# A change to a kernel

A Trainium2 kernel in Tile. Each change is traced through the code before it is run; then its result is given, and at the end why.

## The inputs

From the reference program:

~~~python
D_MODEL = 1024
BATCH = 1
SEQ = 256
DEPTH = 1
CHUNK = 64
MIX_WIDTH = D_MODEL
CONV_WIDTH = MIX_WIDTH // 2
CONV_KSIZE = 31
RW_WIDTH = MIX_WIDTH - CONV_WIDTH
RW_HEAD_DIM = 64
RW_HEADS = RW_WIDTH // RW_HEAD_DIM
LORA_W = 64
LORA_A = 64
LORA_G = 128
RW_PROJ = 3 * RW_WIDTH + LORA_W + LORA_A + LORA_G
IN_PROJ = 2 * CONV_WIDTH + RW_PROJ
PEER_HEADS = 8
PEER_NKEYS = 128
PEER_TOPK = 16
PEER_QDIM = 256
PEER_N_EXPERTS = PEER_NKEYS * PEER_NKEYS
PEER_TOKEN_BLOCK = 128
ALPHA = (2.0 * DEPTH) ** 0.25
BETA = (8.0 * DEPTH) ** -0.25
LN_EPS = 1e-5
GN_EPS = 64e-5
MEM_LEN = 256
HEAD_DIM = 64
EPS = 1e-6
CONV_CH = D_MODEL // 4
MOBA_WIDTH = D_MODEL // 2
N_MOBA_HEADS = MOBA_WIDTH // HEAD_DIM
GLA_WIDTH = D_MODEL // 4
N_GLA_HEADS = 4
GLA_DV = GLA_WIDTH // N_GLA_HEADS
GLA_DK = GLA_DV // 2
GLA_KEY_WIDTH = N_GLA_HEADS * GLA_DK
GLA_GATE_RANK = 16
GLA_GATE_NORMALIZER = 16.0
GLA_CHUNK = 64
MOBA_BLOCK = 256
MOBA_TOPK = 3
MOBA_QCHUNK = 32
CONV_K = 3
N_XATTN_HEADS = 4
def setup_inputs(seed=0):
    out = dict(first_inputs(seed))
    for name, value in second_inputs(seed + 1).items():
        if name != "x":
            out[name + "_2"] = value
    return out
def setup_inputs(seed=0):
    import zlib
    import numpy as np
    out = dict(_drawn_inputs(seed))
    spreads = {}
    factors = {'cond_b': 3.762,
     'conv_b': 6.8,
     'conv_ln_g': 8.0,
     'conv_ln_b': 8.0,
     'rw_w2': 8.0,
     'rw_a0': 8.0,
     'rw_kk': 8.0,
     'rw_ka': 7.241,
     'rw_rk': 3.635,
     'rw_lnx_g': 8.0,
     'rw_lnx_b': 8.0,
     'sc_conv_b_2': 6.086,
     'gla_b_gate_2': 8.0,
     'gla_norm_g_2': 3.992,
     'norm_xattn_g_2': 8.0,
     'norm_mem_g_2': 7.272,
     'ffn_conv_b_2': 23.459,
     'norm_ffn_g_2': 8.0}
    for name, (base, spread) in spreads.items():
        noise = np.random.default_rng([zlib.crc32(name.encode()), seed]).standard_normal(out[name].shape)
        drawn = base * np.exp(spread * noise) if base else spread * noise
        out[name] = __import__('jax').numpy.asarray(drawn.astype(out[name].dtype))
    for name, factor in factors.items():
        out[name] = (out[name] * factor).astype(out[name].dtype)
    return out
~~~

## The kernel

This version passes the check below. Parts that the changes do not touch are left out, as marked.

~~~python
import math
from contextlib import ExitStack
import numpy as np
import concourse.bass as bass
import concourse.tile as tile
from concourse import mybir
from concourse._compat import with_exitstack
F32 = mybir.dt.float32
F32R = mybir.dt.float32r
BF16 = mybir.dt.bfloat16
F16 = mybir.dt.float16
U32 = mybir.dt.uint32
AF = mybir.ActivationFunctionType
OP = mybir.AluOpType
AX = mybir.AxisListType
P = 128
T = 256
D = 1024
KC = 8
ALPHA = 2.0 ** 0.25
LN_EPS = 1e-5
GN_EPS = 64e-5
EPS = 1e-6
RES_EPS = LN_EPS / ALPHA**2
NEXP = 128
NFF = 2752
NZA = 74
NTK = 18
W2_ORDER = (0, 4, 1, 5, 2, 6, 3, 7, 24, 19, 18, 8, 9, 10, 11, 20, 21, 22, 23, 14, 15, 16, 17, 12, 13)
WO2_ORDER = (6, 7, 2, 3, 4, 5, 0, 1)
COLS = [
    ("c", 8), ("cond_b", 48), ("mu_shift", 14), ("conv_w", 124), ("conv_b", 4), ("conv_ln_g", 4),
    ("conv_ln_b", 4), ("rw_a0", 4), ("rw_kk", 4), ("rw_ka", 4), ("rw_rk", 4), ("rw_lnx_g", 4),
    ("rw_lnx_b", 4), ("ln1_g", 8), ("ln1_b", 8), ("ln2_g", 8), ("ln2_b", 8),
    ("norm_mix_g_2", 8), ("norm_xattn_g_2", 8), ("norm_mem_g_2", 8), ("norm_ffn_g_2", 8),
# ... lines 36 to 43 left out
NCOL = _o
C64 = -math.exp(-0.5)
def _consts():
    i = np.arange(P)
    parts = {}
    parts["ident"] = np.eye(P)
    parts["ones"] = np.ones((P, P))
    parts["bones"] = (i[:, None] // 64 == i[None, :] // 64) * 1.0
    mid = (i[:, None] < 64) * 1.0
    inc = (i[:, None] <= i[None, :]) * 1.0
    tri = np.concatenate([-mid, inc - mid, mid], 1)
    parts["tri_w"] = tri * np.float32(C64)
    parts["tri_g"] = tri / 16.0
    parts["msk"] = np.concatenate([i[:, None] < i[None, :], i[:, None] <= i[None, :]], 1) * 1.0
    parts["hblk"] = (i[:, None] // 32 == np.arange(T)[None, :] // 64) * 1.0
    lv = []
    for n in (1, 2, 4, 8, 16, 32, 64):
        a, b = i[:, None], i[None, :]
        lv.append((a // (2 * n) == b // (2 * n)) & (b % (2 * n) >= n) & (a % (2 * n) < n))
    parts["lvl"] = np.concatenate(lv, 1) * 1.0
    parts["eps"] = np.broadcast_to(np.array([LN_EPS, GN_EPS, EPS, RES_EPS])[None, :], (P, 4))
    parts["iota"] = np.broadcast_to(i[None, :], (P, P)) * 1.0
    parts["iota16"] = np.broadcast_to(np.arange(16)[None, :], (P, 16)) * 1.0
    tt = np.concatenate([i, i + P])
    rel = np.arange(T)[None, :] - tt[:, None]
    rel = np.where(rel <= 0, rel, -1.0e9)
    parts["rel"] = np.concatenate([rel[:P, :P], rel[P:]], 1)
    group = {"ident": 0, "ones": 0, "bones": 0, "eps": 0, "tri_w": 1, "msk": 1, "lvl": 1, "iota": 2, "iota16": 2}
    off, arrs = {}, ([], [], [], [])
    for k, v in parts.items():
        w = group.get(k, 3)
        off[k] = (w, sum(a.shape[1] for a in arrs[w]), v.shape[1])
        arrs[w].append(v.astype(np.float32))
    return off, [np.ascontiguousarray(np.concatenate(a, 1)) for a in arrs]
CONST_OFF, CONST = _consts()
def _col(v):
    v = np.asarray(v).reshape(-1)
    return v.reshape(-1, P).T
def _blocks(w):
    k, n = w.shape
    return np.ascontiguousarray(w.reshape(k // P, P, n // P, P).transpose(2, 1, 0, 3).reshape(n // P, P, k))
def _host(i):
    i = {k: np.asarray(v) for k, v in i.items()}
    a = {}
    a["xT"] = np.ascontiguousarray(i["x"][0].T.reshape(KC, P, T).transpose(1, 0, 2))
    a["memT"] = np.ascontiguousarray(i["mem_2"][0].T.reshape(KC, P, T).transpose(1, 0, 2))
    a["c_row"] = np.ascontiguousarray(np.broadcast_to(i["c"], (P, D)))
    fcw, fcb = i["ffn_conv_w_2"][0], i["ffn_conv_b_2"][0]
    order = np.concatenate([np.arange(0, 21 * P), np.arange(NFF, NFF + 21 * P), np.arange(21 * P, NFF), np.arange(NFF + 21 * P, 2 * NFF)])
    src = {
        "conv_w": i["conv_w"].reshape(31, 4, P).transpose(1, 0, 2).reshape(-1),
        "sc_conv_w_2": i["sc_conv_w_2"][0].reshape(3, 2, P).transpose(1, 0, 2).reshape(-1),
        "gla_norm_g_2": np.concatenate([i["gla_norm_g_2"][0], i["gla_norm_g_2"][0]]),
        "ffn_conv_w_2": fcw[:, order].reshape(3, 43, P).transpose(1, 0, 2).reshape(-1),
        "ffn_conv_b_2": fcb[order],
    }
    a["cols"] = np.ascontiguousarray(np.concatenate([_col(src.get(n, i[n])) for n, _ in COLS], 1))
    a["consts0"], a["consts1"], a["consts2"], a["consts3"] = CONST
    pairs = [j for b in range(8) for j in (b, 8 + b)] + list(range(16, 48))
    a["cond"] = i["cond_w"].T.reshape(48, P, D)[pairs].transpose(1, 0, 2)
    w = i["w_in"]
    wr = w[:, 1024:]
    cv = [_blocks(w[:, n * P : (n + 1) * P]) for b in (2, 3, 0) for n in (4 + b, b)]
    head = np.concatenate([wr[:, 1536:], wr[:, 512:1024], w[:, 5 * P : 6 * P], w[:, P : 2 * P]], 1)
    a["w_in"] = np.concatenate([head.reshape(KC, P, D), _blocks(wr[:, :512]), _blocks(wr[:, 1024:1536])] + cv, 0)
    a["w2"] = np.concatenate([i["rw_w2"], i["rw_w0"][None, :]], 0)
    a["a2"] = np.ascontiguousarray(i["rw_a2"])
    a["g2"] = np.ascontiguousarray(i["rw_g2"])
# ... lines 112 to 126 left out
    wd = i["ffn_w_down_2"][0]
    a["w_down"] = np.concatenate([wd, wd[21 * P:]], 0).reshape(22, P, D)
    return {k: np.ascontiguousarray(v) for k, v in a.items()}
def r3(ap, b):
    return ap.rearrange("p (b t) -> p b t", b=b)
@with_exitstack
def body(ctx: ExitStack, tc: tile.TileContext, A: dict, out: bass.AP):
    nc = tc.nc
    pe, act, dve, pool, sp = nc.tensor, nc.scalar, nc.vector, nc.gpsimd, nc.sync
    cp = ctx.enter_context(tc.tile_pool(name="cp", bufs=1))
    wp = ctx.enter_context(tc.tile_pool(name="wp", bufs=1))
    pp = ctx.enter_context(tc.tile_pool(name="pp", bufs=8, space=bass.MemoryType.PSUM))
    def bank(name="bk"):
        return pp.tile([P, 512], F32, tag="bk", name=name)
    cols = cp.tile([P, NCOL], F32, name="cols")
    cst = [cp.tile(CONST[0].shape, F32, name="cst0"), None, cp.tile(CONST[2].shape, F32, name="cst2"), None]
    def col(name, j=0, n=1):
        o = COL0[name] + j
        return cols[:, o : o + n]
    def con(name):
        w, o, n = CONST_OFF[name]
        return cst[w][:, o : o + n]
    xres = cp.tile([P, KC, T], F32, name="xres")
# ... lines 150 to 153 left out
    ident, ones, bones = con("ident"), con("ones"), con("bones")
    mod = cp.tile([P, 48], F32, name="mod")
    omu = cp.tile([P, 14], F32, name="omu")
    def wraw(src):
        t = wp.tile([P, D], F32, tag="wraw", name="wraw", bufs=3)
        sp.dma_start(t, src)
        return t
    def wsplit(raw, sub=None):
        hi = wp.tile([P, D], F32R, tag="whi", name="whi", bufs=3)
        lo = wp.tile([P, D], F32R, tag="wlo", name="wlo", bufs=3)
        act.activation(hi, raw, AF.Copy)
        (sub or dve).tensor_tensor(lo, raw, hi, op=OP.subtract)
        return hi, lo
    def wload(src, sub=None):
        return wsplit(wraw(src), sub)
    def mm3(wh, wl, job):
        for k, (o, ahi, alo, first, last) in enumerate(job):
            w = wh[:, k * P : (k + 1) * P]
            pe.matmul(o, w, ahi, start=first, stop=False)
            pe.matmul(o, w, alo, start=False, stop=False)
        for k, (o, ahi, alo, first, last) in enumerate(job):
            pe.matmul(o, wl[:, k * P : (k + 1) * P], ahi, start=False, stop=last)
# ... lines 176 to 185 left out
    def ahead():
        key = next(seq)
        if key:
            n, j = key
            cur.append((key, wload(A[n][j], pool if j % 2 and (n == "wq" or n == "u" and j < 2 * NTK) else dve)))
    def take(key):
        got, w = cur.pop(0)
        assert got == key, (got, key)
        return w
    def project(n, j, o, ahi, alo):
        mm3(*take((n, j)), [(o, ahi[:, k], alo[:, k], k == 0, k == KC - 1) for k in range(KC)])
        ahead()
    def kjob(acc, ahi, alo, first, last):
        return [(accv(acc, b), ahi, alo, first and b % 2 == 0, last and b % 2 == 1) for b in range(KC)]
    def project_k(n, j, acc, ahi, alo, first, last):
        mm3(*take((n, j)), kjob(acc, ahi, alo, first, last))
        ahead()
    def accv(acc, b):
        return acc[b // 2][:, (b % 2) * T : (b % 2) * T + T]
    def rms_split(x3, gname, hi, lo, sq, b):
        g = col(gname, b)
        act.activation(hi[:, b], x3[:, b], AF.Copy, scale=g)
        dve.scalar_tensor_tensor(lo[:, b], x3[:, b], g, hi[:, b], op0=OP.mult, op1=OP.subtract)
        act.activation(sq[:, b], x3[:, b], AF.Square)
    def rms_scale(sq, rs):
        ps = bank()
        colsum(ps[:, :T], ones, sq, KC)
        rsqrt_(rs, ps[:, :T], 1.0 / D, EPS)
    def evac(dst, ps, rs):
        dve.tensor_tensor(dst, ps, rs, op=OP.mult)
    def hs(h):
        return slice((h % 2) * 64, (h % 2) * 64 + 64)
    def asplit(hi, lo, x):
        act.activation(hi, x, AF.Copy)
        dve.tensor_tensor(lo, x, hi, op=OP.subtract)
    def bc(ap, n):
        return ap[:, None, :].to_broadcast([P, n, ap.shape[-1]])
    EPSC = {LN_EPS: 0, GN_EPS: 1, EPS: 2, RES_EPS: 3}
    def rsqrt_(o, src, scale, eps):
        e = con("eps")[:, EPSC[eps] : EPSC[eps] + 1] if eps else 0.0
        act.activation(o, src, AF.Ln, scale=scale, bias=e)
        act.activation(o, o, AF.Exp, scale=-0.5)
    def colsum(o, lhs, x3, n):
        for b in range(n):
            pe.matmul(o, lhs, x3[:, b], start=b == 0, stop=b == n - 1)
    def layer_norm(pl, x3, xc, sq, n, nm, eps=LN_EPS):
        ps = bank()
        colsum(ps[:, :T], ones, x3, n)
        mean = pl.tile([P, T], F32, tag="ln_mean", name=f"mean_{nm}")
        act.activation(mean, ps[:, :T], AF.Copy, scale=1.0 / (n * P))
        ps2 = bank()
        for b in range(n):
            dve.tensor_tensor(xc[:, b], x3[:, b], mean, op=OP.subtract)
            act.activation(sq[:, b], xc[:, b], AF.Square)
            pe.matmul(ps2[:, :T], ones, sq[:, b], start=b == 0, stop=b == n - 1)
        rstd = pl.tile([P, T], F32, tag="ln_rstd", name=f"rstd_{nm}")
        rsqrt_(rstd, ps2[:, :T], 1.0 / (n * P), eps)
        return rstd
    def modmul(w, b, c_row, junk):
        dve.scalar_tensor_tensor(junk, w, 1.0, c_row, op0=OP.mult, op1=OP.mult, accum_out=mod[:, b : b + 1])
    def modblk(b, c_row, junk):
        modmul(wraw(A["cond"][:, b]), b, c_row, junk)
    def modfin(b0, n, one):
        m = mod[:, b0 : b0 + n]
        if one:
            dve.scalar_tensor_tensor(m, m, 1.0, col("cond_b", b0, n), op0=OP.add, op1=OP.add)
        else:
            dve.tensor_tensor(m, m, col("cond_b", b0, n), op=OP.add)
    dr = ctx.enter_context(tc.tile_pool(name="dr", bufs=1, space=bass.MemoryType.DRAM))
    xk_d = dr.tile([P, 2, T], F32, name="xk_d")
    xv_d = dr.tile([P, 2, T], F32, name="xv_d")
    c0 = ExitStack()
    ph0 = c0.enter_context(tc.tile_pool(name="ph0", bufs=1))
    with ExitStack() as c1:
        pa = c1.enter_context(tc.tile_pool(name="pa", bufs=1))
        def tl(shape, name, tag=None, dt=F32, bufs=1):
            return (ph0 if tag in ("X3", "X4") else pa).tile(shape, dt, tag=tag or name, name=name, bufs=bufs)
        c_row = tl([P, D], "c_row")
        sp.dma_start(c_row, A["c_row"])
        act.activation(c_row, c_row, AF.Silu)
        junk = tl([P, D], "junk", dt=BF16)
        cw4 = tl([P, 4, D], "cw", "AR")
        pair, raws = [], []
        def pair_load():
            k = len(pair)
            src = A["cond"][:, 2 * k : 2 * k + 2]
            if k < 4:
# ... lines 273 to 288 left out
        for _ in range(KC):
# ... lines 290 to 297 left out
        def keep_warm(n):
            ps = bank("warm")
            for _ in range(n):
                pe.matmul(ps, zw[:, 0:P], zw, start=True, stop=True)
# ... lines 302 to 309 left out
        ps = bank()
# ... lines 311 to 314 left out
        ps = bank()
# ... lines 316 to 325 left out
        def mods(b):
            modmul(pair[b][0], b, c_row, junk)
            modmul(pair[b][1], 8 + b, c_row, junk)
            modfin(b, 1, False)
            modfin(8 + b, 1, True)
        mods(0)
        for b in range(KC):
            dve.tensor_tensor(xc[:, b], xc[:, b], rstd, op=OP.mult)
            act.activation(xc[:, b], xc[:, b], AF.Identity, scale=mod[:, 8 + b : 9 + b], bias=mod[:, b : b + 1])
            for k, (o, x, _, first, last) in enumerate(kjob(acc, xc[:, b], None, b == 0, b == KC - 1)):
                pe.matmul(o, raws[b][:, k * P : (k + 1) * P], x, start=first, stop=last)
            if b + 1 < KC:
                mods(b + 1)
            asplit(ahi[:, b], alo[:, b], xc[:, b])
        pool.tensor_scalar(omu, col("mu_shift", 0, 14), -1.0, 1.0, op0=OP.mult, op1=OP.add)
        sp.dma_start(w2, A["w2"])
        sp.dma_start(a2[64:P, :], A["a2"])
        ahead()
        ahead()
        sp.dma_start(cst[1], A["consts1"])
        sp.dma_start(g2, A["g2"])
        sp.dma_start(cst[2], A["consts2"])
        ug = tl([P, 4, 30 + T], "ug")
        yc = tl([P, 4, T], "yc")
        pool.memset(ug[:, :, 0:30], 0.0)
        taps = []
        def proj(blk):
            ps = bank()
            project("w_in", blk, ps[:, :T], ahi, alo)
            return ps[:, :T]
        def conv_in(b, gate, val):
            sgt = tl([P, T], "sgt")
            act.activation(sgt, gate(), AF.Sigmoid)
            dve.tensor_tensor(ug[:, b, 30:], val(), sgt, op=OP.mult)
            taps.extend((b, j) for j in range(31))
        def conv(n, on_dve=False):
            for _ in range(min(n, len(taps))):
                b, j = taps.pop(0)
                w, u = col("conv_w", b * 31 + j), ug[:, b, j : j + T]
                if j == 0:
                    act.activation(yc[:, b], u, AF.Identity, scale=w, bias=col("conv_b", b))
                elif on_dve:
                    dve.scalar_tensor_tensor(yc[:, b], u, w, yc[:, b], op0=OP.mult, op1=OP.add)
                else:
                    tp = tl([P, T], "tp", bufs=2)
                    act.activation(tp, u, AF.Copy, scale=w)
                    pool.tensor_tensor(yc[:, b], yc[:, b], tp, op=OP.add)
        def shifted(ps, mu_j, dst):
            act.activation(dst, ps, AF.Copy, scale=omu[:, mu_j : mu_j + 1])
            dve.scalar_tensor_tensor(dst[:, 1:], ps[:, : T - 1], col("mu_shift", mu_j), dst[:, 1:], op0=OP.mult, op1=OP.add)
        X1 = tl([P, 2, 4, T], "X1")
        X2 = tl([P, 2, 4, T], "X2")
        X3 = tl([P, 2, 4, T], "X3", "X3")
# ... lines 379 to 387 left out
        vT = tl([P, 4, T], "vT")
# ... lines 389 to 393 left out
        AR = tl([P, 2, 4, 2, 2, P], "AR")
        for pr in range(2):
            pool.memset(AR[64 - pr * 64 : P - pr * 64, pr], 0.0)
        def c2(t3):
            return t3.rearrange("p h (c t) -> p h c t", c=2)
        def bsum(x3):
            o = [bank(), bank()]
            for j in range(2):
                pe.matmul(o[j], bones, x3[:, 2 * j : 2 * j + 2], start=True, stop=True)
            return o
        R0, V0 = 8, 12
# ... lines 405 to 415 left out
            ps = bank()
            pe.matmul(ps, th[:, tb * P : (tb + 1) * P], w2, start=True, stop=True)
            act.activation(sg[:, tb], ps, AF.Sigmoid)
        conv(2)
        shifted(proj(R0 + 1), 1, rT[:, 1])
        for hp in range(4):
            ps = bank()
            pe.matmul(ps[:, :T], a2[:, hp * P : (hp + 1) * P], wdad, start=True, stop=True)
            act.activation(aT[:, hp], ps[:, :T], AF.Sigmoid, bias=col("rw_a0", hp))
        conv(2)
        shifted(proj(R0 + 2), 2, rT[:, 2])
        for hp in range(4):
            act.activation(t1[:, hp], kT[:, hp], AF.Square, scale=col("rw_kk", hp))
        conv(2)
        ss = bsum(t1)
        for j in range(2):
            dve.tensor_scalar(t1[:, 2 * j : 2 * j + 2], r3(ss[j], 2), 1e-24, None, op0=OP.max)
        act.activation(t1, t1, AF.Ln)
        act.activation(t1, t1, AF.Exp, scale=-0.5)
        shifted(proj(R0 + 3), 3, rT[:, 3])
        def decays(hp):
            ps = bank()
            for tb in range(2):
                pe.matmul(ps[:, tb * 130 : tb * 130 + 130], sg[:, tb, hp * P : (hp + 1) * P], con("tri_w"), start=True, stop=True)
            pv = ps[:, 0:260].rearrange("p (t n) -> p t n", t=2)
            act.activation(Pf[:, hp], pv, AF.Exp)
            act.activation(iP[:, hp].rearrange("p (t n) -> p t n", t=2), pv[:, :, 1:129], AF.Exp, scale=-1.0)
        decays(0)
        conv(2)
        shifted(proj(V0), 8, vT[:, 0])
        decays(1)
        decays(2)
        conv(2)
        for hp in range(4):
            dve.scalar_tensor_tensor(kk[:, hp], kT[:, hp], col("rw_kk", hp), t1[:, hp], op0=OP.mult, op1=OP.mult)
        shifted(proj(V0 + 1), 9, vT[:, 1])
        decays(3)
        dve.tensor_tensor(bT, kk, aT, op=OP.mult)
        conv(3)
        dve.tensor_tensor(bT, bT, iP, op=OP.mult)
        conv(3)
        conv_in(2, lambda: proj(16), lambda: proj(17))
        for pr in range(2):
            dve.scalar_tensor_tensor(AR[hs(pr), pr, :, :, 0], c2(kk)[hs(pr)], -1.0, Ppr[hs(pr)], op0=OP.mult, op1=OP.mult)
        conv(6)
        shifted(proj(V0 + 2), 10, vT[:, 2])
        dve.tensor_tensor(AR[hs(0), 0, :, :, 1], c2(rT)[hs(0)], Pin[hs(0)], op=OP.mult)
        conv(3)
        shifted(proj(V0 + 3), 11, vT[:, 3])
        dve.tensor_tensor(AR[hs(1), 1, :, :, 1], c2(rT)[hs(1)], Pin[hs(1)], op=OP.mult)
        conv(3)
        oka = tl([P, 4], "oka")
        pool.tensor_scalar(oka, col("rw_ka", 0, 4), -1.0, 1.0, op0=OP.mult, op1=OP.add)
        for hp in range(4):
            dve.tensor_scalar(t2[:, hp], aT[:, hp], col("rw_ka", hp), oka[:, hp : hp + 1], op0=OP.mult, op1=OP.add)
        dve.tensor_tensor(kT, kT, t2, op=OP.mult)
        conv_in(3, lambda: proj(18), lambda: proj(19))
        dve.tensor_tensor(ktT, kT, iP, op=OP.mult)
        conv(6)
        for hp in range(4):
            dve.scalar_tensor_tensor(kT[:, hp], rT[:, hp], col("rw_rk", hp), kT[:, hp], op0=OP.mult, op1=OP.mult)
        conv_in(0, lambda: proj(20), lambda: proj(21))
        conv(6)
        for hp in range(4):
            ps = bank()
            pe.matmul(ps[:, :T], g2[:, hp * P : (hp + 1) * P], gd, start=True, stop=True)
# ... lines 482 to 484 left out
        for j in range(2):
            dve.tensor_tensor(bon[:, 2 * j : 2 * j + 2], r3(bns[j], 2), vT[:, 2 * j : 2 * j + 2], op=OP.mult)
        AB = tl([P, 16, 2, P], "ABt", "AB")
        AK = tl([P, 16, 2, P], "AKt", "AK")
        mskb = con("msk")[:, None, :].to_broadcast([P, 2, 256])
        def amat(src, dst, u0):
            ps = bank()
            for uu in range(2):
                u = u0 + uu
                tb, h = u // 8, u % 8
                pe.matmul(ps[:, uu * T : (uu + 1) * T], src[:, h // 2, tb * P : (tb + 1) * P], AR[:, h % 2, h // 2, tb].rearrange("p a t -> p (a t)"), start=True, stop=True)
            dve.tensor_tensor(dst[:, u0 : u0 + 2].rearrange("p u a t -> p u (a t)"), r3(ps, 2), mskb, op=OP.mult)
        TT = tl([P, 16, P], "TT", "X1")
        TN = tl([P, 16, P], "TN", "X2")
        W = tl([P, 16, P], "W", "X3")
        idb = ident[:, None, :].to_broadcast([P, 4, P])
        offs = {}
        def gsl(g):
            return slice(g * 4, g * 4 + 4)
        def lv_off(li, g):
            off = tl([P, 4, P], "off", bufs=4)
            lv = con("lvl")[:, li * P : li * P + P]
            pool.tensor_tensor(off, AB[:, gsl(g), 0, :], lv[:, None, :].to_broadcast([P, 4, P]), op=OP.mult)
            offs[li, g] = off
        def lv0(g):
            off = offs[0, g]
            dve.tensor_tensor(TT[:, gsl(g)], off, idb, op=OP.add)
            ps = bank()
            for uu in range(4):
                pe.matmul(ps[:, uu * P : (uu + 1) * P], off[:, uu], ident, start=True, stop=True)
            dve.tensor_tensor(TN[:, gsl(g)], r3(ps, 4), idb, op=OP.add)
        def lvW(li, g):
            off = offs.pop((li, g))
            ps = bank()
            for uu in range(4):
                pe.matmul(ps[:, uu * P : (uu + 1) * P], off[:, uu], TN[:, g * 4 + uu], start=True, stop=True)
            act.activation(W[:, gsl(g)], r3(ps, 4), AF.Copy)
            if li < 6:
                lv_off(li + 1, g)
        def lvD(li, g):
            if li < 6:
                ps2 = bank()
                for uu in range(4):
                    pe.matmul(ps2[:, uu * P : (uu + 1) * P], TT[:, g * 4 + uu], W[:, g * 4 + uu], start=True, stop=True)
                dve.tensor_tensor(TN[:, gsl(g)], TN[:, gsl(g)], r3(ps2, 4), op=OP.add)
            ps1 = bank()
            for uu in range(4):
                pe.matmul(ps1[:, uu * P : (uu + 1) * P], W[:, g * 4 + uu], TT[:, g * 4 + uu], start=True, stop=True)
            dve.tensor_tensor(TT[:, gsl(g)], TT[:, gsl(g)], r3(ps1, 4), op=OP.add)
        vN = tl([P, 2, 512], "vN")
        bN = tl([P, 512], "bN")
        kN = tl([P, 512], "kN")
        RH0 = tl([P, 8, 64], "RH0")
        RH1 = tl([P, 8, 2, 64], "RH1")
        def to_tok(srcs, dst):
            ps = bank()
            for hp in range(4):
                pe.transpose(ps[:, hp * P : (hp + 1) * P], srcs(hp), ident)
            act.activation(dst, ps, AF.Copy)
        def akv(g):
            ps = bank()
            tb = g // 2
            for uu in range(4):
                u = g * 4 + uu
                hp = (u % 8) // 2
                pe.matmul(ps[:, uu * P : (uu + 1) * P], AK[:, u, 0], vN[:, tb, hp * P : (hp + 1) * P], start=True, stop=True)
            h0 = (g % 2) * 4
            for pr in range(2):
# ... lines 553 to 558 left out
        def side():
            for u0 in range(0, 16, 2):
                amat(ktT, AK, u0)
                yield
            for tb in range(2):
                to_tok(lambda hp: vT[:, hp, tb * P : (tb + 1) * P], vN[:, tb])
                yield
            to_tok(lambda hp: bT[:, hp, 0:P], bN)
            yield
            to_tok(lambda hp: ktT[:, hp, 0:P], kN)
            yield
            for pr in range(2):
                ps = bank()
                for hp in range(4):
                    pe.transpose(ps[:, hp * P : (hp + 1) * P], AR[:, pr, hp, 1, 0], ident)
                act.activation(RH1.rearrange("p (h r) x n -> p r h x n", r=2)[:, pr, :, 0], ps.rearrange("p (h r n) -> p r h n", h=4, r=2)[:, pr], AF.Copy)
                yield
            for g in range(4):
                akv(g)
                yield
        for u0 in range(0, 16, 4):
            amat(bT, AB, u0)
            amat(bT, AB, u0 + 2)
            lv_off(0, u0 // 4)
        sd = side()
        for g in range(4):
            next(sd)
            lv0(g)
            lv_off(1, g)
            conv(2)
            conv(2, True)
        mrest = iter(range(16, 40))
        todo = [(li, g) for li in range(1, 7) for g in range(4)]
        lvW(*todo[0])
        for k, (li, g) in enumerate(todo):
            if k + 1 < len(todo):
                lvW(*todo[k + 1])
            lvD(li, g)
            next(sd, None)
            conv(2)
            conv(3, True)
            if k % 2:
                modblk(next(mrest), c_row, junk)
            if k == 16:
                conv(len(taps))
                xcc, sqc = tl([P, 4, T], "xcc", "vT"), tl([P, 4, T], "sqc", "ug")
                rstdc = layer_norm(pa, yc, xcc, sqc, 4, "conv")
                ychi, yclo = tl([P, 4, T], "ychi", "yc", F32R), tl([P, 4, T], "yclo", "ug", F32R)
                for b in range(4):
                    dve.tensor_tensor(xcc[:, b], xcc[:, b], rstdc, op=OP.mult)
                    act.activation(xcc[:, b], xcc[:, b], AF.Silu, scale=col("conv_ln_g", b), bias=col("conv_ln_b", b))
                    asplit(ychi[:, b], yclo[:, b], xcc[:, b])
        for b in mrest:
            modblk(b, c_row, junk)
        modfin(16, 8, False)
        dve.tensor_scalar(mod[:, 16:24], mod[:, 16:24], 1.0 / ALPHA, None, op0=OP.mult)
        modfin(24, 8, False)
        modfin(32, 8, True)
        HG = tl([P, 16, 2, 64], "HG", "X4")
# ... lines 618 to 636 left out
        ps = bank()
# ... lines 638 to 644 left out
        QT = tl([P, 4, P], "QT", "RH1")
        ps = bank()
# ... lines 647 to 660 left out
        ps = bank()
# ... lines 662 to 698 left out
        def memkv(b):
            ps = bank()
            project("xwkv", b, ps[:, :T], m_s[:, 0], m_s[:, 1])
            evac(xk[:, b] if b < 2 else xv[:, b - 2], ps[:, :T], mrs)
# ... lines 703 to 732 left out
    with ExitStack() as c2:
        ph = c2.enter_context(tc.tile_pool(name="ph", bufs=1))
        hkT = ph.tile([P, 3, T], F32, name="hkT")
        ZGa = ph.tile([P, NZA, T], F32, name="ZGa")
        zgb = []
        ck = ExitStack()
        pk = ck.enter_context(tc.tile_pool(name="pk", bufs=1))
        vals = pk.tile([P, 2, 2, 8, 16], F32, name="vals")
        idxs = pk.tile([P, 2, 2, 8, 16], U32, name="idxs")
        io16 = pk.tile([P, 16], BF16, name="io16")
        act.activation(io16, con("iota16"), AF.Copy)
        def top16(x, scr, v, i):
            dve.max(v[:, 0:8], x)
            dve.match_replace(scr, v[:, 0:8], x, -3.0e38)
            dve.max_index(i[:, 0:8], v[:, 0:8], x)
            dve.max(v[:, 8:16], scr)
            dve.max_index(i[:, 8:16], v[:, 8:16], scr)
        stage = {}
        def query(h):
            q = pk.tile([P, 2, T], F32, tag="q", name="q", bufs=2)
# ... lines 753 to 756 left out
            ky = pk.tile([P, 2, P], F32, tag="ky", name="ky", bufs=2)
# ... lines 758 to 762 left out
            s_ = pk.tile([P, 2, 2, P], F32, tag="s_", name="s_", bufs=3)
            act.activation(s_.rearrange("p a b n -> p (a b n)"), ps, AF.Copy)
            stage[h] = s_
        def topk_steps():
            for h in range(8):
                for tb in range(2):
                    for half in range(2):
                        scr = pk.tile([P, P], F32, tag="scr", name="scr", bufs=2)
                        top16(stage[h][:, tb, half], scr, vals[:, tb, half, h], idxs[:, tb, half, h])
                        yield
            for tb in range(2):
                cand = pk.tile([P, 8, 16, 16], F32, tag="k8a", name="cand")
                v1, v2 = vals[:, tb, 0], vals[:, tb, 1]
                sh = [P, 8, 16, 16]
                sc = pk.tile([P, 8, 16], F32, tag="sc", name="sc")
                ci = pk.tile([P, 8, 16], U32, tag="ci", name="ci")
                for h in range(8):
                    pool.tensor_tensor(cand[:, h], v1[:, h, :, None].to_broadcast(sh[:1] + sh[2:]), v2[:, h, None, :].to_broadcast(sh[:1] + sh[2:]), op=OP.add)
                    scr2 = pk.tile([P, T], F32, tag="scr2", name="scr2", bufs=2)
                    top16(cand[:, h].rearrange("p a b -> p (a b)"), scr2, sc[:, h], ci[:, h])
                    yield
                ex = pk.tile([P, 8, 16], F32, tag="ex", name="ex")
                sm = pk.tile([P, 8, 1], F32, tag="sm", name="sm")
# ... lines 786 to 792 left out
                for half in range(2):
                    ab = pk.tile([P, 8, 16], U32, tag="ab", name="ab", bufs=2)
# ... lines 795 to 798 left out
                    abf = pk.tile([P, 8, 16], BF16, tag="abf", name="abf", bufs=2)
                    dve.tensor_copy(abf, ab)
                    ib = pk.tile([P, 8, 16], BF16, tag="ib", name="ib", bufs=2)
                    dve.tensor_copy(ib, idxs[:, tb, half])
                    eq = pk.tile([P, 8, 16, 16], BF16, tag="eq", name="eq")
# ... lines 804 to 807 left out
                    sel = pk.tile([P, 8, 16], F32, tag="sel", name="sel", bufs=2)
# ... lines 809 to 822 left out
        def gate_octet(to, nj):
            sh = [P, 4, P, 2]
            tsl = slice(to * 8, to * 8 + 8)
            def tok2(ap):
                return ap[:, tsl].rearrange("p (q r) -> p q r", r=2)[:, :, None, :].to_broadcast(sh)
            ga, gb, gh = (pg.tile(sh, F16, tag="g1h", name=n, bufs=5) for n in ("ga", "gb", "gh"))
# ... lines 829 to 849 left out
        def u_pair(jp, nt):
            ps = bank()
            for jj in range(2):
                project("u", 2 * jp + jj, ps[:, jj * T : (jj + 1) * T], hhi, hlo)
            j = 2 * jp
            dst = ZGa[:, j : j + 2] if j < NZA else zgb[0][:, j - NZA : j - NZA + 2]
            z = r3(ps, 2)
            if nt < T:
                act.activation(dst[:, :, nt:], z[:, :, nt:], AF.Gelu)
            if nt:
                act.activation(z[:, :, :nt], z[:, :, :nt], AF.Gelu)
                dve.tensor_tensor(dst[:, :, :nt], dst[:, :, :nt], z[:, :, :nt], op=OP.mult)
# ... lines 862 to 865 left out
        for _ in steps:
            pass
        ck.close()
        pz = c2.enter_context(tc.tile_pool(name="pz", bufs=1))
        ZGb = pz.tile([P, NEXP - NZA, T], F32, name="ZGb")
        zgb.append(ZGb)
        cg = ExitStack()
        pg = cg.enter_context(tc.tile_pool(name="pg", bufs=1))
        ghl = pg.tile([P, 2, T], F16, name="ghl")
        act.activation(ghl[:, 0], hkT[:, 0], AF.Copy, scale=2.0**15)
        dve.scalar_tensor_tensor(ghl[:, 1], hkT[:, 0], 2.0**15, ghl[:, 0], op0=OP.mult, op1=OP.subtract)
        i16 = pg.tile([P, 2, T], F16, name="i16")
        act.activation(i16, hkT[:, 1:3], AF.Copy)
        io2 = pg.tile([P, P, 2], F16, name="io2")
# ... lines 880 to 888 left out
        pv = c2.enter_context(tc.tile_pool(name="pv", bufs=1))
        c_row, junk = pv.tile([P, D], F32, name="c_row2"), pv.tile([P, D], BF16, name="junk2")
        act.dma_start(c_row, A["c_row"])
        y2 = [[bank() for _ in range(2)] for _ in range(2)]
        def down_v(j, zh, zl):
            wh, wl = take(("v", j))
            first, last = j == 0, j == NEXP - 1
            for k, (z, w) in enumerate(((zh, wh), (zl, wh), (zh, wl))):
                for tb in range(2):
                    for half in range(2):
                        pe.matmul(y2[tb][half], z[:, tb * P : (tb + 1) * P], w[:, half * 512 : half * 512 + 512], start=first and k == 0, stop=last and k == 2)
            ahead()
        for g in range(NEXP // 4):
            tg = ("X3", "X4")[g % 2]
            zs = ph0.tile([P, 2, 4, T], F32R, tag=tg, name="zs")
# ... lines 904 to 916 left out
        y2s = ph0.tile([P, 2, 2, 512], F32, tag="X3", name="y2s")
# ... lines 918 to 930 left out
    with ExitStack() as c3:
        pb = c3.enter_context(tc.tile_pool(name="pb", bufs=1))
        cst[3] = pb.tile(CONST[3].shape, F32, name="cst3")
        act.dma_start(cst[3], A["consts3"])
        xc = pb.tile([P, KC, T], F32, tag="b8a", name="xc_ln2")
        sq = pb.tile([P, KC, T], F32, tag="b8b", name="sq_ln2")
        rstd = layer_norm(pb, xres, xc, sq, KC, "ln2", RES_EPS)
        hi = pb.tile([P, KC, T], F32R, tag="hi", name="hi")
        lo = pb.tile([P, KC, T], F32R, tag="lo", name="lo")
        sq2 = pb.tile([P, KC, T], F32, tag="b8b", name="sq_mix")
# ... lines 941 to 950 left out
        rs = pb.tile([P, T], F32, tag="rs", name="rs", bufs=2)
        rms_scale(sq2, rs)
        rs8 = pb.tile([P, T], F32, tag="rs8", name="rs8")
        dve.tensor_scalar(rs8, rs, 0.125, None, op0=OP.mult)
        def pblk(j):
            ps = bank()
            project("w_in_2", j, ps[:, :T], hi, lo)
            return ps[:, :T]
        def t3(n, name, w=T, dt=F32, tag=None, bufs=1):
            return pb.tile([P, n, w], dt, tag=tag or name, name=name, bufs=bufs)
        mq = pb.tile([P, 2, 4, T], F32, name="mq")
        xq = pb.tile([P, 2, 2, T], F32, name="xq")
# ... lines 963 to 965 left out
        kdm = pb.tile([P, 4, T], F32, name="kdm")
# ... lines 967 to 972 left out
        gg = pb.tile([17, P], F32, name="gg")
        act.dma_start(gg, A["gg"])
        lra = pb.tile([17, T], F32, name="lra")
# ... lines 976 to 980 left out
        def tok(src, n, dst):
            ps = bank()
            for b in range(n):
                pe.transpose(ps[:, b * P : (b + 1) * P], src(b), ident)
            act.activation(dst, ps[:, : n * P], AF.Copy)
        mvN = t3(2, "mvN", 512)
        S = t3(8, "S", 384)
        rel = con("rel")
        mx, sm = t3(8, "mx", 2), t3(8, "sm", 2)
        HALF = ((0, slice(0, P)), (1, slice(P, 384)))
        def mo_qk(i):
            ps = pblk(i) if i else pq[0]
            for pr in range(2):
                dve.tensor_tensor(mq[hs(pr), pr, i], ps[hs(pr)], rs8[hs(pr)], op=OP.mult)
            evac(mk[:, i], pblk(4 + i) if i else pq[1], rs)
# ... lines 996 to 1008 left out
        def mo_pv(hp):
            po = bank()
            pTs = []
            for h in (2 * hp, 2 * hp + 1):
# ... lines 1013 to 1015 left out
                pT = pb.tile([P, 384], F32, tag="pT", name="pT", bufs=2)
# ... lines 1017 to 1026 left out
        kdN = pb.tile([P, P], F32, name="kdN")
        gvN = t3(2, "gvN")
        AT = pb.tile([P, 2, 4, P], F32, name="AT")
        Sg = pb.tile([P, T], F32, name="Sg")
        gsc = pb.tile([P, 1], F32, name="gsc")
        oT, osq = t3(2, "oT"), t3(2, "osq")
        def gla_decay():
            dve.tensor_copy(lra[0:16, :], lr[0:16, 0])
            ps = bank()
            for tb in range(2):
                pe.matmul(ps[:, tb * P : (tb + 1) * P], lra[:, tb * P : (tb + 1) * P], gg, start=True, stop=True)
            z = r3(ps[:, :T], 2)
            dve.tensor_scalar(la, z, 0.0, None, op0=OP.min)
            dve.scalar_tensor_tensor(e1, la, 2.0, z, op0=OP.mult, op1=OP.subtract)
            act.activation(e1, e1, AF.Exp)
            act.activation(e1, e1, AF.Ln, bias=1.0)
            dve.tensor_tensor(la, la, e1, op=OP.subtract)
# ... lines 1044 to 1056 left out
        def gla_att():
            tok(lambda b: kd[:, 0], 1, kdN)
            for tb in range(2):
                tok(lambda b: gv_[:, b, tb * P : (tb + 1) * P], 2, gvN[:, tb])
                ps = bank()
                for h in range(4):
                    pe.matmul(ps[:, h * P : (h + 1) * P], kdm[:, h, tb * P : (tb + 1) * P], qd[:, tb], start=True, stop=True)
                dve.tensor_copy(AT[:, tb], r3(ps, 4))
                pool.affine_select(AT[:, tb], AT[:, tb], pattern=[[0, 4], [1, P]], compare_op=OP.is_ge, fill=0.0, base=0, channel_multiplier=-1)
            ps = bank()
            pe.matmul(ps[:, :T], kdN, gvN[:, 0], start=True, stop=True)
            dve.scalar_tensor_tensor(Sg, ps[:, :T], gsc, con("hblk"), op0=OP.mult, op1=OP.mult)
        def gla_out():
            po = bank()
            for h in range(4):
                for tb in range(2):
                    o0 = (h // 2) * T + tb * P
                    pe.matmul(po[hs(h), o0 : o0 + P], gvN[:, tb, h * 64 : h * 64 + 64], AT[:, tb, h], start=True, stop=True)
            act.activation(oT, r3(po, 2), AF.Copy)
            po = bank()
            for hp in range(2):
                pe.matmul(po[:, hp * P : (hp + 1) * P], Sg[:, hp * P : (hp + 1) * P], qd[:, 1], start=True, stop=True)
            dve.tensor_tensor(oT[:, :, P:], oT[:, :, P:], r3(po[:, :T], 2), op=OP.add)
            act.activation(osq, oT, AF.Square)
        def gla_norm():
            ps = bank()
            pe.matmul(ps, bones, osq, start=True, stop=True)
            rsqrt_(osq, r3(ps, 2), 1.0 / 64, EPS)
            dve.scalar_tensor_tensor(oT, oT, col("gla_norm_g_2"), osq, op0=OP.mult, op1=OP.mult)
            dve.tensor_tensor(oT, oT, go, op=OP.mult)
            asplit(yhi[:, 6:8], ylo[:, 6:8], oT)
        def sconv():
            dve.tensor_tensor(chh[:, :, 2:], chh[:, :, 2:], cc, op=OP.mult)
            for b in range(2):
                act.activation(cc[:, b], chh[:, b, 0:T], AF.Identity, scale=col("sc_conv_w_2", b * 3), bias=col("sc_conv_b_2", b))
                for j in (1, 2):
                    dve.scalar_tensor_tensor(cc[:, b], chh[:, b, j : j + T], col("sc_conv_w_2", b * 3 + j), cc[:, b], op0=OP.mult, op1=OP.add)
                dve.tensor_tensor(cc[:, b], cc[:, b], cb[:, b], op=OP.mult)
                asplit(yhi[:, b], ylo[:, b], cc[:, b])
# ... lines 1096 to 1133 left out
        hi = pb.tile([P, KC, T], F32R, tag="hi", name="hi")
        lo = pb.tile([P, KC, T], F32R, tag="lo", name="lo")
        sq = pb.tile([P, KC, T], F32, tag="b8b", name="sq_xa")
        rs = pb.tile([P, T], F32, tag="rs", name="rs", bufs=2)
# ... lines 1138 to 1144 left out
        rs8 = pb.tile([P, T], F32, tag="rs8", name="rs8")
        dve.tensor_scalar(rs8, rs, 0.125, None, op0=OP.mult)
        xo_hi, xo_lo = t3(2, "xo_hi", dt=F32R), t3(2, "xo_lo", dt=F32R)
        XS = t3(8, "XS", 384, tag="S").rearrange("p (h t) n -> p h t n", t=2)[:, :, :, 0:T]
        mx2, sm2 = t3(4, "mx2", 2), t3(4, "sm2", 2)
        def xa_s(h):
            for tb in range(2):
                ps = bank()
                pe.matmul(ps[:, :T], xq[:, h % 2, h // 2, tb * P : (tb + 1) * P], xk[:, h // 2], start=True, stop=True)
                dve.tensor_reduce(mx2[:, h, tb : tb + 1], ps[:, :T], axis=AX.X, op=OP.max, negate=True)
                act.activation(XS[:, h, tb], ps[:, :T], AF.Exp, bias=mx2[:, h, tb : tb + 1], accum_out=sm2[:, h, tb : tb + 1])
            dve.reciprocal(sm2[:, h], sm2[:, h])
            for tb in range(2):
                dve.tensor_scalar(XS[:, h, tb], XS[:, h, tb], sm2[:, h, tb : tb + 1], None, op0=OP.mult)
        def xa_pv(hp):
            po = bank()
            xps = []
            for h in (2 * hp, 2 * hp + 1):
                xpT = pb.tile([P, 2, T], F32, tag="xpT", name="xpT", bufs=2)
# ... lines 1164 to 1183 left out
        hi = pb.tile([P, KC, T], F32R, tag="hi", name="hi")
        lo = pb.tile([P, KC, T], F32R, tag="lo", name="lo")
        sq = pb.tile([P, KC, T], F32, tag="b8b", name="sq_ffn")
        rs = pb.tile([P, T], F32, tag="rs", name="rs", bufs=2)
# ... lines 1188 to 1191 left out
        def up(blk):
            ps = bank()[:, :T]
            project("w_up", blk, ps, hi, lo)
            return ps
        def conv_blk(blk, ps):
            u_ = pb.tile([P, T], F32, tag="fu", name="fu", bufs=4)
            evac(u_, ps, rs)
            y_ = pb.tile([P, T], F32, tag="fy", name="fy", bufs=4)
            w0, w1, w2_ = (col("ffn_conv_w_2", blk * 3 + j) for j in range(3))
            act.activation(y_, u_, AF.Identity, scale=w2_, bias=col("ffn_conv_b_2", blk))
            dve.scalar_tensor_tensor(y_[:, 1:], u_[:, : T - 1], w1, y_[:, 1:], op0=OP.mult, op1=OP.add)
            dve.scalar_tensor_tensor(y_[:, 2:], u_[:, : T - 2], w0, y_[:, 2:], op0=OP.mult, op1=OP.add)
            return y_
        def down(k, fh, fl):
            project_k("w_down", k, acc, fh, fl, k == 0, k == 21)
        pend = []
        for k in range(22):
            fh = pb.tile([P, T], F32R, tag="fh", name="fh", bufs=4)
            fl = pb.tile([P, T], F32R, tag="fl", name="fl", bufs=4)
# ... lines 1211 to 1217 left out
            else:
                y_ = conv_blk(42, up(42))
                ya = pb.tile([P, T], F32, tag="fy", name="fy", bufs=4)
                yg = pb.tile([P, T], F32, tag="fy", name="fy", bufs=4)
# ... lines 1222 to 1235 left out
        sq = pb.tile([P, KC, T], F32, tag="b8b", name="sq_fin")
        ps = bank()
# ... lines 1238 to 1240 left out
        rs = pb.tile([P, T], F32, tag="rs", name="rs_fin", bufs=2)
        rsqrt_(rs, ps[:, :T], 1.0 / D, EPS)
        o8 = pb.tile([P, KC, T], F32, tag="b8a", name="o8")
# ... lines 1244 to 1252 left out
def kernel(**inputs):
# ... lines 1254 to 1257 left out
    for name, a in _host(inputs).items():
        arrays[f"in_{name}_dram"] = a
        A[name] = nc.dram_tensor(f"in_{name}_dram", a.shape, mybir.dt.from_np(a.dtype), kind="ExternalInput").ap()
    o = nc.dram_tensor("out_0_dram", (P, KC, T), F32, kind="ExternalOutput").ap()
# ... lines 1262 to 1267 left out
~~~

## The check

Each version is built for the chip and then run in the instruction-level simulator with its race detector on. The run must end, and the outputs must be finite and agree with the reference within bounds. A version can fail by a data race, a semaphore race, a deadlock, NaN or inf, wrong values, a read of memory that it has not written, or a refusal by the build. The simulator fills memory that was never written with NaN and refuses most reads of bytes that still belong to an earlier tile. Tile gives a tile its slot at its first write; tiles of one tag take their slots in the order in which the code first writes them, while other ready work may be reordered; a deadlock over slots is found when the kernel is built.

## Change 1, to the kernel above

~~~diff
--- before.py
+++ after.py
@@ -26,10 +26,11 @@
 NFF = 2752
 NZA = 74
 NTK = 18
+UW = 30 + 256 + 1
 W2_ORDER = (0, 4, 1, 5, 2, 6, 3, 7, 24, 19, 18, 8, 9, 10, 11, 20, 21, 22, 23, 14, 15, 16, 17, 12, 13)
 WO2_ORDER = (6, 7, 2, 3, 4, 5, 0, 1)
 COLS = [
-    ("c", 8), ("cond_b", 48), ("mu_shift", 14), ("conv_w", 124), ("conv_b", 4), ("conv_ln_g", 4),
+    ("c", 8), ("cond_b", 48), ("mu_shift", 14), ("conv_w", 128), ("conv_b", 4), ("conv_ln_g", 4),
     ("conv_ln_b", 4), ("rw_a0", 4), ("rw_kk", 4), ("rw_ka", 4), ("rw_rk", 4), ("rw_lnx_g", 4),
     ("rw_lnx_b", 4), ("ln1_g", 8), ("ln1_b", 8), ("ln2_g", 8), ("ln2_b", 8),
     ("norm_mix_g_2", 8), ("norm_xattn_g_2", 8), ("norm_mem_g_2", 8), ("norm_ffn_g_2", 8),
@@ -61,6 +62,7 @@
         a, b = i[:, None], i[None, :]
         lv.append((a // (2 * n) == b // (2 * n)) & (b % (2 * n) >= n) & (a % (2 * n) < n))
     parts["lvl"] = np.concatenate(lv, 1) * 1.0
+    parts["m32"] = (i[:, None] % 32 == np.arange(32)[None, :]) * 1.0
     parts["eps"] = np.broadcast_to(np.array([LN_EPS, GN_EPS, EPS, RES_EPS])[None, :], (P, 4))
     parts["iota"] = np.broadcast_to(i[None, :], (P, P)) * 1.0
     parts["iota16"] = np.broadcast_to(np.arange(16)[None, :], (P, 16)) * 1.0
@@ -68,7 +70,7 @@
     rel = np.arange(T)[None, :] - tt[:, None]
     rel = np.where(rel <= 0, rel, -1.0e9)
     parts["rel"] = np.concatenate([rel[:P, :P], rel[P:]], 1)
-    group = {"ident": 0, "ones": 0, "bones": 0, "eps": 0, "tri_w": 1, "msk": 1, "lvl": 1, "iota": 2, "iota16": 2}
+    group = {"ident": 0, "ones": 0, "bones": 0, "eps": 0, "tri_w": 1, "msk": 1, "lvl": 1, "m32": 1, "iota": 2, "iota16": 2}
     off, arrs = {}, ([], [], [], [])
     for k, v in parts.items():
         w = group.get(k, 3)
@@ -91,7 +93,7 @@
     fcw, fcb = i["ffn_conv_w_2"][0], i["ffn_conv_b_2"][0]
     order = np.concatenate([np.arange(0, 21 * P), np.arange(NFF, NFF + 21 * P), np.arange(21 * P, NFF), np.arange(NFF + 21 * P, 2 * NFF)])
     src = {
-        "conv_w": i["conv_w"].reshape(31, 4, P).transpose(1, 0, 2).reshape(-1),
+        "conv_w": np.concatenate([i["conv_w"], np.zeros((1, 512), np.float32)], 0).reshape(8, 4, 4, 4, 32).transpose(2, 3, 0, 1, 4).reshape(-1),
         "sc_conv_w_2": i["sc_conv_w_2"][0].reshape(3, 2, P).transpose(1, 0, 2).reshape(-1),
         "gla_norm_g_2": np.concatenate([i["gla_norm_g_2"][0], i["gla_norm_g_2"][0]]),
         "ffn_conv_w_2": fcw[:, order].reshape(3, 43, P).transpose(1, 0, 2).reshape(-1),
@@ -252,6 +254,7 @@
         else:
             dve.tensor_tensor(m, m, col("cond_b", b0, n), op=OP.add)
     dr = ctx.enter_context(tc.tile_pool(name="dr", bufs=1, space=bass.MemoryType.DRAM))
+    ug_d = [dr.tile([P, UW], F32, name=f"ug_d{b}") for b in range(4)]
     xk_d = dr.tile([P, 2, T], F32, name="xk_d")
     xv_d = dr.tile([P, 2, T], F32, name="xv_d")
     c0 = ExitStack()
@@ -345,10 +348,10 @@
         sp.dma_start(cst[1], A["consts1"])
         sp.dma_start(g2, A["g2"])
         sp.dma_start(cst[2], A["consts2"])
-        ug = tl([P, 4, 30 + T], "ug")
+        ug = tl([P, 4, UW], "ug")
         yc = tl([P, 4, T], "yc")
         pool.memset(ug[:, :, 0:30], 0.0)
-        taps = []
+        pool.memset(ug[:, :, UW - 1 :], 0.0)
         def proj(blk):
             ps = bank()
             project("w_in", blk, ps[:, :T], ahi, alo)
@@ -356,20 +359,25 @@
         def conv_in(b, gate, val):
             sgt = tl([P, T], "sgt")
             act.activation(sgt, gate(), AF.Sigmoid)
-            dve.tensor_tensor(ug[:, b, 30:], val(), sgt, op=OP.mult)
-            taps.extend((b, j) for j in range(31))
-        def conv(n, on_dve=False):
-            for _ in range(min(n, len(taps))):
-                b, j = taps.pop(0)
-                w, u = col("conv_w", b * 31 + j), ug[:, b, j : j + T]
-                if j == 0:
-                    act.activation(yc[:, b], u, AF.Identity, scale=w, bias=col("conv_b", b))
-                elif on_dve:
-                    dve.scalar_tensor_tensor(yc[:, b], u, w, yc[:, b], op0=OP.mult, op1=OP.add)
-                else:
-                    tp = tl([P, T], "tp", bufs=2)
-                    act.activation(tp, u, AF.Copy, scale=w)
-                    pool.tensor_tensor(yc[:, b], yc[:, b], tp, op=OP.add)
+            dve.tensor_tensor(ug[:, b, 30 : 30 + T], val(), sgt, op=OP.mult)
+            sp.dma_start(ug_d[b], ug[:, b])
+            i = len(stack)
+            us = cv[:, (i % 2) * UC : (i % 2 + 1) * UC].rearrange("p (q t) -> p q t", q=4)
+            for k in range(4):
+                sp.dma_start(us[32 * k : 32 * k + 32], ug_d[b].rearrange("(q c) x -> c q x", q=4)[:, :, k : k + 28 + T])
+            stack[b] = (us, cv[:, 2 * UC : 2 * UC + 1024].rearrange("p (j c) -> p j c", c=32) if i % 2 else tl([P, 32, 32], "wd", "RH1"))
+        UC = 4 * (28 + T)
+        cv = tl([P, 4096], "cv", "AK")
+        stack = {}
+        def conv(b):
+            us, wd = stack[b]
+            wc = col("conv_w", b * 32, 32)
+            pool.tensor_tensor(wd, con("m32")[:, None, :].to_broadcast([P, 32, 32]), wc[:, :, None].to_broadcast([P, 32, 32]), op=OP.mult)
+            ps = bank()
+            for j in range(8):
+                for q in range(4):
+                    pe.matmul(ps[32 * q : 32 * q + 32, 0:T], wd[:, q * 8 + j], us[:, q, 4 * j : 4 * j + T], start=j == 0, stop=j == 7)
+            act.activation(yc[:, b], ps[:, 0:T], AF.Identity, bias=col("conv_b", b))
         def shifted(ps, mu_j, dst):
             act.activation(dst, ps, AF.Copy, scale=omu[:, mu_j : mu_j + 1])
             dve.scalar_tensor_tensor(dst[:, 1:], ps[:, : T - 1], col("mu_shift", mu_j), dst[:, 1:], op0=OP.mult, op1=OP.add)
@@ -416,17 +424,14 @@
             ps = bank()
             pe.matmul(ps, th[:, tb * P : (tb + 1) * P], w2, start=True, stop=True)
             act.activation(sg[:, tb], ps, AF.Sigmoid)
-        conv(2)
         shifted(proj(R0 + 1), 1, rT[:, 1])
         for hp in range(4):
             ps = bank()
             pe.matmul(ps[:, :T], a2[:, hp * P : (hp + 1) * P], wdad, start=True, stop=True)
             act.activation(aT[:, hp], ps[:, :T], AF.Sigmoid, bias=col("rw_a0", hp))
-        conv(2)
         shifted(proj(R0 + 2), 2, rT[:, 2])
         for hp in range(4):
             act.activation(t1[:, hp], kT[:, hp], AF.Square, scale=col("rw_kk", hp))
-        conv(2)
         ss = bsum(t1)
         for j in range(2):
             dve.tensor_scalar(t1[:, 2 * j : 2 * j + 2], r3(ss[j], 2), 1e-24, None, op0=OP.max)
@@ -441,29 +446,23 @@
             act.activation(Pf[:, hp], pv, AF.Exp)
             act.activation(iP[:, hp].rearrange("p (t n) -> p t n", t=2), pv[:, :, 1:129], AF.Exp, scale=-1.0)
         decays(0)
-        conv(2)
         shifted(proj(V0), 8, vT[:, 0])
         decays(1)
         decays(2)
-        conv(2)
         for hp in range(4):
             dve.scalar_tensor_tensor(kk[:, hp], kT[:, hp], col("rw_kk", hp), t1[:, hp], op0=OP.mult, op1=OP.mult)
         shifted(proj(V0 + 1), 9, vT[:, 1])
         decays(3)
         dve.tensor_tensor(bT, kk, aT, op=OP.mult)
-        conv(3)
         dve.tensor_tensor(bT, bT, iP, op=OP.mult)
-        conv(3)
         conv_in(2, lambda: proj(16), lambda: proj(17))
+        conv(1)
         for pr in range(2):
             dve.scalar_tensor_tensor(AR[hs(pr), pr, :, :, 0], c2(kk)[hs(pr)], -1.0, Ppr[hs(pr)], op0=OP.mult, op1=OP.mult)
-        conv(6)
         shifted(proj(V0 + 2), 10, vT[:, 2])
         dve.tensor_tensor(AR[hs(0), 0, :, :, 1], c2(rT)[hs(0)], Pin[hs(0)], op=OP.mult)
-        conv(3)
         shifted(proj(V0 + 3), 11, vT[:, 3])
         dve.tensor_tensor(AR[hs(1), 1, :, :, 1], c2(rT)[hs(1)], Pin[hs(1)], op=OP.mult)
-        conv(3)
         oka = tl([P, 4], "oka")
         pool.tensor_scalar(oka, col("rw_ka", 0, 4), -1.0, 1.0, op0=OP.mult, op1=OP.add)
         for hp in range(4):
@@ -471,11 +470,10 @@
         dve.tensor_tensor(kT, kT, t2, op=OP.mult)
         conv_in(3, lambda: proj(18), lambda: proj(19))
         dve.tensor_tensor(ktT, kT, iP, op=OP.mult)
-        conv(6)
         for hp in range(4):
             dve.scalar_tensor_tensor(kT[:, hp], rT[:, hp], col("rw_rk", hp), kT[:, hp], op0=OP.mult, op1=OP.mult)
+        conv(2)
         conv_in(0, lambda: proj(20), lambda: proj(21))
-        conv(6)
         for hp in range(4):
             ps = bank()
             pe.matmul(ps[:, :T], g2[:, hp * P : (hp + 1) * P], gd, start=True, stop=True)
@@ -582,11 +580,10 @@
             lv_off(0, u0 // 4)
         sd = side()
         for g in range(4):
-            next(sd)
             lv0(g)
             lv_off(1, g)
-            conv(2)
-            conv(2, True)
+            if g % 2 == 0:
+                conv(3 - g * 3 // 2)
         mrest = iter(range(16, 40))
         todo = [(li, g) for li in range(1, 7) for g in range(4)]
         lvW(*todo[0])
@@ -595,12 +592,9 @@
                 lvW(*todo[k + 1])
             lvD(li, g)
             next(sd, None)
-            conv(2)
-            conv(3, True)
             if k % 2:
                 modblk(next(mrest), c_row, junk)
-            if k == 16:
-                conv(len(taps))
+            if k == 6:
                 xcc, sqc = tl([P, 4, T], "xcc", "vT"), tl([P, 4, T], "sqc", "ug")
                 rstdc = layer_norm(pa, yc, xcc, sqc, 4, "conv")
                 ychi, yclo = tl([P, 4, T], "ychi", "yc", F32R), tl([P, 4, T], "yclo", "ug", F32R)
~~~

### Trace

1. Hunks in order.
- Constants: `UW = 287`; `conv_w` goes from 124 to 128 columns; a new `m32` of 32 columns joins constant group 1.
- `_host`: `conv_w` is padded to 32 taps and permuted.
- DRAM pool: four tiles `ug_d{b}` of [P, 287].
- `ug` widens to [P, 4, 287], with a second memset on its last column.
- `conv_in` now stores `ug[:, b]` to DRAM and gathers it back into `us`, a slice of `cv` (tag "AK"). `wd` lives in tag "RH1" or in `cv`.
- `conv(b)` becomes 32 matmuls into one PSUM bank plus one activation into `yc[:, b]`.
- Old `conv(n)` calls disappear; `conv(1)` and `conv(2)` are placed between the `conv_in` calls. `conv(3)` and `conv(0)` go into the `lv0` loop, which loses its `next(sd)`.
- The convolution layer norm moves from `k == 16` to `k == 6`. Its tiles use tags "vT", "ug" and "yc".

2. Do the weights land on the right taps? The reshape `(8, 4, 4, 4, 32)` indexes (j, k, b, q, c), and the transpose gives (b, q, j, k, c). `_col` then puts row 32k+c in column b*32 + q*8 + j. `wd[p, q*8+j, c']` keeps rows with p % 32 == c', so the matmul sums over k the product w[4j+k, 32q+c'] times `us[32k+c', q, 4j+t]`. The gather sets `us[32k+c, q, x]` to `ug[32q+c, x+k]`. The product is therefore tap 4j+k at ug index 4j+k+t, as before. Concatenation needs a two-dimensional `conv_w`; its definition is not printed.

3. Bounds. The gather with k=3 reads columns 3 to 286 of 287. The last matmul reads 28 to 283 of 284. Tap 31 reaches column 286 with weight zero. `pool.memset(ug[:, :, UW - 1 :], 0.0)` makes that column finite, so no 0 times NaN arises. Columns 0:30 and 30:286 are written by the other memset and by the multiply, before the store.

4. `cv` layout: UC = 4*284 = 1136. Two `us` slices end at 2272 and the odd `wd` ends at 3296, inside 4096. `AK` is also 16*2*128 = 4096 floats. `wd` in "RH1" is 1024 floats, equal to RH1's 8*2*64.

5. Is any `us` overwritten early? The printed calls are for b = 2, 3, 0, and the host order puts b=1 first (its call is in lines left out), giving i = 1, 2, 3 after i = 0. b=3 reuses b=1's half after `conv(1)`, and b=0 reuses b=2's half after `conv(2)`. Tile orders these by its access history, including the DRAM store and gathers.

6. PSUM: four groups share one bank, each starting at `ps[32 * q : 32 * q + 32, 0:T]`. The Trainium skill's PSUM page says a first matmul clears bits only over the bank times the quadrants it writes. Each group owns one quadrant, so `start=j == 0` harms no neighbour. Start partitions 0, 32, 64, 96 are legal column tiles by the TensorE page. The multiply on `pool` touches only SBUF.

7. The `lv0` loop: g=0 calls `conv(3)`; g=2 calls `conv(3 - 6 // 2)`, that is `conv(0)`. All four convolutions precede the layer norm. `AK` is first written by `amat(ktT, AK, u0)` at the first `next(sd)`, now at k=0 of the main loop, after every use of `cv` in the code. RH1 comes later still. Both tags hand over in code order.

8. Space: `ug` grows 16 bytes, `cols` 16, `m32` 128, while the two `tp` buffers (2 KiB) leave. No sum is needed for the phase in which pool `pa` is open.

9. Now the moved layer norm. `xcc` is `tl([P, 4, T], "xcc", "vT")` with one buffer, so its first write waits until `vT` is released by all its readers. Are those readers all earlier?
`side()` yields in this order: eight `amat` steps (0 to 7), then two `to_tok(lambda hp: vT[...], vN[:, tb])` steps (8 and 9), then bN, kN and the rest, 18 in all.

10. Counting under the old code: four `next(sd)` in the `lv0` loop plus k = 0 to 16 make 21 calls, so the generator was exhausted by `k == 16` and every `vT` read was already written. Under the new code the four are gone. At k=6 seven calls have run, covering steps 0 to 6, the `amat` calls at u0 = 0 to 12. The eighth `amat` runs at k=7; the two `vT` transposes are written at k=8 and k=9, after `xcc` is used.

11. Can the scheduler still hoist those transposes ahead of the `xcc` write? They need `vT`, `ident` and a bank. `vT` and `ident` are ready. The bank is `ps = bank()` in `to_tok`, a tile of tag "bk".
In `layer_norm`, `ps2 = bank()` comes earlier in code. Its first write is `pe.matmul(ps2[:, :T], ones, sq[:, b], ...)` with b=0, which needs `sq[:, 0]`, which needs `xc[:, 0]`, the first write of `xcc`.
Tiles of one tag are first written in code order, so `to_tok`'s bank cannot be first written before `ps2`.

12. The cycle is closed: `xcc` waits for `vT`'s release; the release waits for the transposes of steps 8 and 9; these wait for a "bk" tile behind `ps2`; `ps2` waits for `sq[:, 0]`, hence for `xcc`. Eight banks do not help, since order, not count, blocks. The first `ps` of `layer_norm` is unaffected, reading only `yc`.

13. The other tags of the moved block do not add to it. `sqc` in "ug" follows the last store of `ug` in `conv_in`, and `yclo` follows `sqc`. `ychi` in "yc" follows the subtraction from `yc`, all earlier in code.

14. Weighing: the convolution arithmetic, bounds and buffer reuse hold. The slot cycle over "vT" and "bk" follows from code order on any schedule, and is expected to be found while the kernel is built, before any value is computed. The forecast is a deadlock.

Verdict before the run: it deadlocks (chance of passing: 4 in 100).

### Result

The version deadlocked.

~~~text
DeadlockException: Deadlock detected!
Tile memT_2252 (needed by I-2253, InstDMACopy from kernel.py::683) is waiting for a slot of tag 'X3' of pool 'ph0' (bufs=1); all of that tag's slots are held by W_1050.
Tile off_1436 (needed by I-1437, InstTensorTensor from kernel.py::505) is waiting for a slot of tag 'off' (without tag= or offset=, a tile's tag is its name) of pool 'pa' (bufs=4); all of that tag's slots are held by off_1291, off_1318, off_1342, off_1369.
Tile xcc_1387 (needed by I-1397, InstTensorTensor from kernel.py::240) is waiting for a slot of tag 'vT' of pool 'pa' (bufs=1); all of that tag's slots are held by vT_378.
Tile whi_2023 (needed by I-2025, InstActivation from kernel.py::166) is waiting for a slot of tag 'whi' (without tag= or offset=, a tile's tag is its name) of pool 'wp' (bufs=3); all of that tag's slots are held by whi_1017, whi_1993, whi_985.
Tile wraw_2148 (needed by I-2149, InstDMACopy from kernel.py::161) is waiting for a slot of tag 'wraw' (without tag= or offset=, a tile's tag is its name) of pool 'wp' (bufs=3); all of that tag's slots are held by wraw_2021, wraw_2059, wraw_2098.
If the tiles on a line above must be live at the same time, raise bufs= for their tag or give some of them another tag.
  line 1256, in kernel: with tile.TileContext(nc) as tc:
~~~

## Trying a fix

Steps 10 to 12 found this fault: xcc_1387, needed by I-1397, waits for the 'vT' slot that vT_378 holds. The other message lines are likely work stalled behind it. A repair must put the block after the second `vT` transpose; `k == 9` is the first such place.

~~~diff
--- before.py
+++ after.py
@@ -595,5 +595,5 @@
             if k % 2:
                 modblk(next(mrest), c_row, junk)
-            if k == 6:
+            if k == 9:
                 xcc, sqc = tl([P, 4, T], "xcc", "vT"), tl([P, 4, T], "sqc", "ug")
                 rstdc = layer_norm(pa, yc, xcc, sqc, 4, "conv")
~~~

At k=9 ten `next(sd)` calls have run, covering side steps 0 to 9, so both `vT` transposes take their banks before `ps2`. The eight later steps finish by k=17 and, as printed, read `vN`, `bT`, `ktT`, `AR` and `AK`, not `vT`. No tile or space is added. The remaining risk is a left-out `vT` reader in `akv`, or a fault in the new convolution that the deadlock hid; both look small. Chance of passing: 86 in 100.

The patched version passed the check.

The pass confirms that ten `next(sd)` calls before the block are enough, and that no fault lay hidden behind the deadlock in the simulator; the patched version was not run on a chip. The patch cures the fault and gives up three steps of the earlier placement, 9 against 6, still ahead of the old 16. Writing the two `vT` steps first in `side()` should allow `k == 6`; that was not tried. The word "must" before the patch was too strict: a slot for `xcc` apart from `vT`'s would also break the circle if the space allows, and that was not tried either.

## Why change 1 failed

The deciding rule comes from the stated check: a tile takes its slot at its first write, and tiles of one tag are first written in code order. A one-slot tag therefore needs every reader of the old tile free to run before the new tile's first write. The original kernel was protected by 4 + 17 = 21 `next(sd)` calls before its layer norm, more than the 18 steps of `side()`.

On a chip. The build stops while the instructions are being ordered, so no program exists and nothing reaches a chip.

The trace in hindsight. Steps 9 to 12 decided the case and hold. The message shows the `xcc` and `vT` half of the circle; it names no "bk" tile, so that half is inferred from code order, and the patched version's pass agrees with it. Step 2 left open whether `conv_w` is two-dimensional, and step 5 took the b=1 call from left-out lines. The patched version keeps both, so its pass bears them out for the simulator, along with the tap order, bounds and `cv` reuse of steps 2 to 7. The trace named no second fault, and none showed.

To carry over. When a block that reuses a one-slot tag is moved earlier, or generator calls before it are removed, count the generator steps run by then. Check that every reader of the old tile is already written, or that a reader written later needs nothing that waits on the new tile, such as a tile of a tag whose earlier tile waits on the new one.
